# A change to a kernel

A Trainium2 kernel in raw Bass. Each change is traced through the code before it is run; then its result is given, and at the end why.

## The inputs

From the reference program:

~~~python
D_MODEL = 1024
BATCH = 1
SEQ = 128
DEPTH = 2
DEC_BATCH = 1
DEC_SEQ = 128
PAST_LEN = 128
GRID_W = 64
ROPE_BASE = 10000.0
HEAD_DIM = 64
A_HEADS = 6
A_KV_HEADS = 2
A_GROUP = A_HEADS // A_KV_HEADS
WINDOW = 128
WBLK = 128
B_HEADS = 4
NA_KH = 8
NA_KW = 16
C_HEADS = 6
C_Q_RANK = 256
C_KV_RANK = 128
C_NOPE = 64
C_ROPE = 32
C_V = 64
MIX_W = (A_HEADS + B_HEADS + C_HEADS) * HEAD_DIM
IN_WIDTHS = (A_HEADS * HEAD_DIM, A_KV_HEADS * HEAD_DIM, A_KV_HEADS * HEAD_DIM,
             B_HEADS * HEAD_DIM, B_HEADS * HEAD_DIM, B_HEADS * HEAD_DIM,
             C_Q_RANK, C_KV_RANK, C_ROPE)
IN_COLS = sum(IN_WIDTHS)
HEAD_SCALE = HEAD_DIM ** -0.5
C_SCALE = (C_NOPE + C_ROPE) ** -0.5
QBLK = 128
N_EXPERTS = 64
TOP_K = 6
MOE_GROUPS = 8
MOE_TOPK_GROUPS = 4
D_EXPERT = 256
D_SHARED = 256
ROUTED_SCALE = 2.5
MOE_BLK = 128
NEG = -1e30
EPS = 1e-6
kernel_name = "hybrid_dit_prefix_step"
~~~

The reference program's inputs, by name, type and shape:

~~~text
x_prompt: float32 [1, 128, 1024]
x_sample: float32 [1, 128, 1024]
cache_a_k: float32 [1, 2, 128, 2, 64]
cache_a_v: float32 [1, 2, 128, 2, 64]
cache_b_k: float32 [1, 2, 128, 4, 64]
cache_b_v: float32 [1, 2, 128, 4, 64]
cache_c_kv: float32 [1, 2, 128, 128]
cache_c_krope: float32 [1, 2, 128, 32]
c: float32 [1, 1024]
c_ctx: float32 [1024]
norm1_g: float32 [2, 1024]
norm2_g: float32 [2, 1024]
w_ada: float32 [2, 1024, 6144]
b_ada: float32 [2, 6144]
w_in: float32 [2, 1024, 1824]
a_sink: float32 [2, 6]
b_rpb: float32 [2, 4, 15, 31]
c_q_norm_g: float32 [2, 256]
c_w_uq: float32 [2, 256, 576]
c_kv_norm_g: float32 [2, 128]
c_w_ukv: float32 [2, 128, 768]
w_out: float32 [2, 1024, 1024]
router_w: float32 [2, 1024, 64]
router_bias: float32 [2, 64]
exp_w_gate: float32 [2, 64, 1024, 256]
exp_w_up: float32 [2, 64, 1024, 256]
exp_w_down: float32 [2, 64, 256, 1024]
sh_w_gate: float32 [2, 1024, 256]
sh_w_up: float32 [2, 1024, 256]
sh_w_down: float32 [2, 256, 1024]
final_norm_g: float32 [1024]
~~~

## The kernel

This version passes the check below. Parts that the changes do not touch are left out, as marked.

~~~python
from contextlib import ExitStack
import numpy as np
import concourse.bass as bass
from concourse import mybir
F32 = mybir.dt.float32
BF16 = mybir.dt.bfloat16
I32 = mybir.dt.int32
ALU = mybir.AluOpType
ACT = mybir.ActivationFunctionType
AX = mybir.AxisListType
P = 128
DEPTH, D, T = 2, 1024, 128
KD = D // P
NG = 2
# ... lines 15 to 21 left out
O_QA, O_KA, O_VA, O_QB, O_KB, O_VB, O_CQ, O_CKV, O_KR, IN_COLS = OFF
NZ = IN_COLS // 4
HEAD_SCALE = HD ** -0.5
C_SCALE = CD ** -0.5
# ... lines 26 to 29 left out
E, TOP_K, GROUPS, TOP_G, DE = 64, 6, 8, 4, 256
PER = E // GROUPS
ROUTED_SCALE = 2.5
XU = 32
NU = E + XU + 2
FEW = {"S": 1, "D": 2, "Q": 4}
# ... lines 36 to 39 left out
LOOP = 10
# ... lines 41 to 59 left out
    for i, (kind, u) in enumerate(ORDER):
# ... lines 61 to 73 left out
    place, before, holds = [], [], {}
# ... lines 75 to 127 left out
    for kind, u in ORDER:
# ... lines 129 to 133 left out
def backbone(nc, I, consts, skew, rows, O):
    y_prompt, y_sample, new_ak, new_av, new_bk, new_bv, new_ckv, new_kr = O
    ctx = ExitStack()
    with ctx:
# ... lines 138 to 151 left out
        def sem(name):
            return ctx.enter_context(nc.semaphore(name))
        ring_buf = sb("ring", [P, NSLOT * SLOT])
        ring = ring_buf[:].rearrange("p (q w) -> p q w", q=NSLOT)
        xt = sb("xt", [P, KD, NG * T])
# ... lines 157 to 161 left out
        h2 = attn[:, 0:NG * D].rearrange("p (t d) -> p t d", t=NG)
# ... lines 163 to 167 left out
        csilu = sb("csilu", [P, KD, 32])
        ada_sb = sb("ada_sb", [P, 512])
        ctanh = sb("ctanh", [P, NG, KD])
# ... lines 171 to 173 left out
        ms = sb("ms", [P, NG])
        parts = sb("parts", [P, NG, 2])
        rs = sb("rs", [P, NG])
        rdiag = sb("rdiag", [P, NG, T])
        shr = sb("shr", [P, NG * E])
# ... lines 179 to 187 left out
        st = sb("st", [P, 4])
# ... lines 189 to 218 left out
        lg = score_view([NG, E])
        mask = shr[:].rearrange("p (t e) -> p t e", t=NG)
# ... lines 221 to 233 left out
        inr = count_view([E], XU)
# ... lines 235 to 240 left out
        key = list_view([3], E)
        kdiag = list_view([E], E)
        cmpk = list_view([E], E)
        place = list_view([2], E)
        ohr = list_view([E], E)
# ... lines 246 to 256 left out
        sa = moe_view([512])
        ysb = moe_view([D])
        sht = moe_view([2, NG * T])
        shift_rows = kt_buf[:, KEYT * KH * T - NG * D:]
        x1g = kt_buf[:, 0:KD * NG * T].rearrange("p (c n) -> p c n", c=KD)
        last_gains = heads[:, 0:D]
        root = rdiag
# ... lines 264 to 266 left out
        ps = ctx.enter_context(nc.psum_tensor("ps", [P, 8, 512], F32))
        ident = tbl[:, C_ID:C_ID + P]
        xview = ps[:, 0:4, :].rearrange("p b (c n) -> p (b c) n", c=2)
# ... lines 270 to 295 left out
        s_const = sem("s_const")
        s_x = sem("s_x")
        s_vec, s_more_vec = sem("s_vec"), sem("s_more_vec")
        s_small, s_gain, s_router = sem("s_small"), sem("s_gain"), sem("s_router")
        s_skew, s_bias = sem("s_skew"), sem("s_bias")
        s_shift = sem("s_shift")
        s_ring = [sem(f"s_ring{q}") for q in range(NSLOT)]
# ... lines 303 to 322 stand in the diff
            p = PLACE_OF[n]
            return (behind[l] * SLOT // CHUNK + p) % RCH if p < RCH else p
        def last_use(n):
# ... lines 326 to 333 left out
        def down_of(c):
            return chunk(c).rearrange("p (k d) -> p k d", k=2)
# ... lines 336 to 342 left out
        def load_of(part, i, e):
            return LOADS.index((part, i, e))
# ... lines 345 to 400 left out
        def copy_set(eng, n, on_act):
            kind, i = head_sets[n]
            bank = (n + 2) % 6
            scale = 1.0
# ... lines 405 to 411 left out
            else:
                d, at = (P, i) if kind == "q" else (CD, PAIRS + i)
                scale = HEAD_SCALE if kind == "q" else C_SCALE
# ... lines 415 to 422 left out
        def _(sp):
# ... lines 424 to 469 left out
            for l in range(DEPTH):
                w_in, w_out = I["w_in"][l], I["w_out"][l]
                es = entries[l]
                for i, ent in enumerate(es):
# ... lines 474 to 485 left out
                    if i >= NSLOT:
                        before = es[i - NSLOT]
                        if before[0] == "ada":
                            sp.wait_ge(S["ada_mm"], ada_count(before))
                        elif before[0] == "in":
                            sp.wait_ge(S["win_mm"], NWIN * l + before[1] + 1)
                        elif before == ("opening", 2):
                            sp.wait_ge(S["half_mm"], 3)
                        elif before == ("opening", 3):
                            sp.wait_ge(S["half_mm"], 4)
                            sp.wait_ge(S["win_mm"], 2)
                        else:
                            sp.wait_ge(S["win_mm"], before[1])
# ... lines 499 to 521 left out
                        gain_loads(l)
                        attention_loads(l)
                        router_loads(l)
                def load(part, e, c, there):
# ... lines 526 to 534 stand in the diff
                    for g, name in enumerate(("sh_w_gate", "sh_w_up")):
                        sp.dma_start(sh_gate_up[:, g], I[name][l].rearrange("(k p) f -> p k f", p=P)
                                     ).then_inc(s_shared, 16)
                for n in range(AHEAD):
# ... lines 539 to 544 left out
                    if p in (0, 3):
                        before = es[p // 3 - NSLOT]
                        sp.wait_ge(S["ada_mm"] if before[0] == "ada" else S["win_mm"],
# ... lines 548 to 550 left out
                    if p == 6:
                        sp.wait_ge(S["y_mm"], KD * (l + 1))
                    if p == WIDE_C:
                        sp.wait_ge(S["ssq"], 2 * l + 1)
# ... lines 555 to 561 left out
                for i, (kind, u) in enumerate(ORDER):
# ... lines 563 to 579 left out
                    if i == DOWN_LOAD:
# ... lines 581 to 583 left out
                        sp.dma_start(sh_down, I["sh_w_down"][l].rearrange("(k p) d -> p k d", p=P)).then_inc(s_shared, 16)
                    ids = []
                    waited = None
                    for part in PARTS:
                        halved = part == "down" and i == STEPS - 1
                        n = load_of(part, i, 0)
                        for e in range(FEW[kind]):
                            if BEFORE[n + e] is not None:
# ... lines 592 to 594 left out
                                    settle()
                                    waited = (part_b, step_b)
                            c = chunk_of(l, n + e)
# ... lines 598 to 609 stand in the diff
                sp.dma_start(y_prompt[0][:, h * 512:(h + 1) * 512], wide[:, 0, h * 512:(h + 1) * 512]).then_inc(s_y, 16)
                sp.wait_ge(S["fin_a"], h + 1)
                sp.dma_start(y_sample[0][:, h * 512:(h + 1) * 512], wide[:, 1, h * 512:(h + 1) * 512]).then_inc(s_y, 16)
# ... lines 613 to 615 left out
        def _(pool):
            def bias_table(l):
                for h in range(B_H):
                    for r in range(3):
# ... lines 620 to 622 left out
                        src = I["b_rpb"][l, h, rr:rr + 1, :].to_broadcast([GRID_W, RPB_C])
# ... lines 624 to 626 left out
            pool.memset(csilu[:], 0.0).then_inc(s_set, 1)
# ... lines 628 to 631 left out
            pool.dma_start(vec_rows[V_N2:V_QG, 0, :], I["norm2_g"][0].rearrange("(r p) -> r p", p=P)).then_inc(s_more_vec, 16)
            pool.dma_start(vec_rows[V_B:V_N1, 1, :], I["b_ada"][1].rearrange("(r p) -> r p", p=P)).then_inc(s_more_vec, 16)
            pool.dma_start(vec_rows[V_N1:V_N2, 1, :], I["norm1_g"][1].rearrange("(r p) -> r p", p=P)).then_inc(s_more_vec, 16)
            pool.dma_start(vec_rows[V_N2:V_QG, 1, :], I["norm2_g"][1].rearrange("(r p) -> r p", p=P)).then_inc(s_more_vec, 16)
# ... lines 636 to 641 left out
            for l in range(DEPTH):
                pool.wait_ge(S["ms"], 2 * l + 1)
                pool.tensor_tensor(rs[:], ms[:], mhalf[:, 0:NG], ALU.pow).then_inc(S["rs"], 1)
                if l == 0:
                    pool.wait_ge(S["half_mm"], 4)
# ... lines 647 to 674 left out
                pool.tensor_tensor(rs[:], ms[:], mhalf[:, 0:NG], ALU.pow).then_inc(S["rs"], 1)
# ... lines 676 to 679 left out
            pool.tensor_tensor(rs[:], ms[:], mhalf[:, 0:NG], ALU.pow).then_inc(S["rs"], 1)
        @block.tensor
        def _(pe):
# ... lines 683 to 798 left out
            for l in range(DEPTH):
# ... lines 800 to 994 left out
                def norm2_of(k):
# ... lines 996 to 998 left out
                    if k == KD - 1:
                        pe.wait_ge(S["sq"], sq_before(2 * l + 2) + KD)
                        squares_of(KD - 1, 0).then_inc(S["ssq"], 1)
                    pe.wait_ge(S["x1g"], KD * l + k + 1)
# ... lines 1003 to 1005 left out
                    if k == KD - 1:
                        last.then_inc(S["logit"], 1)
                for c in range(KD):
                    if c >= 4:
                        pe.wait_ge(S["x1"], KD * l + c - 3)
                    if c == 0:
                        out_product(1, 0, 4)
                        pe.wait_ge(s_ring[slots[l][("out", 1)]], ring_count(l, ("out", 1)))
                        pe.wait_ge(S["ot_d"], 4 * l + 4)
# ... lines 1015 to 1018 left out
                for t in range(NG):
                    for c in range(KD):
                        pe.matmul(ps[:, 2 + 2 * t + c // 4, (c % 4) * P:(c % 4 + 1) * P], x1g[:, c, t * T:(t + 1) * T],
                                  ident, start=(c % 4 == 0), stop=False, is_transpose=True, skip_group_check=True)
                pe.wait_ge(s_shift, 32 * (l + 1))
                for t in range(NG):
                    pe.wait_ge(S["root"], 2 * l + t + 1)
                    for h in range(2):
                        last = pe.matmul(ps[:, 2 + 2 * t + h, :], root[:, t, :],
                                         shift_rows.rearrange("p (c g n) -> p g c n", c=KD, g=NG)[:, t, 4 * h:4 * h + 4, :],
                                         start=False, stop=True, skip_group_check=True)
                    last.then_inc(S["h2_s"], 1)
                unread(1, 1, 1)
                pe.wait_ge(S["mask"], l + 1)
                pe.matmul(ps[:, 6, 0:E], tbl[:, C_UP:C_UP + P], mask[:, 0, :], start=True, stop=True)
                pe.matmul(ps[:, 6, E:2 * E], tbl[:, C_UP:C_UP + P], mask[:, 1, :], start=True, stop=False)
                pe.matmul(ps[:, 6, E:2 * E], ones[:], mask[:, 0, :], start=False, stop=True)\
                    .then_inc(S["pos_mm"], 1)
                for i in range(NG):
# ... lines 1038 to 1050 stand in the diff
                        last = pe.transpose(ps[0:E, 6, i * T:(i + 1) * T], src, ident)
                    last.then_inc(S["exp_t"], 1)
                def slots_by_unit():
                    pe.wait_ge(S["exp_c"], l + 1)
                    for i in range(4):
                        last = pe.matmul(ps[:, 7, i * E:(i + 1) * E], by_expert[:, i * T:(i + 1) * T], ohr[:],
                                         start=True, stop=True)
                    last.then_inc(S["unit_mm"], 1)
                def shared_gate_up(t):
                    pe.wait_ge(s_shared, 48 * l + 48)
                    pe.wait_ge(S["htn"], l + 1)
# ... lines 1062 to 1065 left out
                def shared_by_feature():
                    for c in range(2):
                        last = pe.transpose(ps[:, 7, c * T:(c + 1) * T], act_[:, 1, c * P:(c + 1) * P], ident)
# ... lines 1069 to 1075 left out
                def count_units():
                    pe.wait_ge(S["nb"], l + 1)
                    pe.matmul(ps[0:XU, 7, 128:128 + 2 * E], nbb[:, 0:XU], tbl[0:E, C_CUM:C_CUM + 2 * E],
                              start=True, stop=True).then_inc(S["cum_mm"], 1)
                def units_by_expert():
                    pe.wait_ge(S["inr"], l + 1)
                    pe.transpose(ps[0:E, 7, 0:XU], inr[:], ident[0:XU, 0:XU]).then_inc(S["one_t"], 1)
# ... lines 1083 to 1090 left out
                def gather(G):
                    pe.wait_ge(S["sel"], G + 1)
                    yield
                    for b in range(2):
                        for c in range(4 * b, 4 * b + 4):
                            for t in range(NG):
                                last = pe.matmul(ps[:, 4 + b, (c % 4) * P:(c % 4 + 1) * P],
                                                 h2[:, t, c * P:(c + 1) * P], pick[:, t, :],
                                                 start=(t == 0), stop=(t == NG - 1))
                        last.then_inc(S["ga" if b == 0 else "gb"], 1)
# ... lines 1101 to 1106 stand in the diff
                                n = load_of(part, i, e)
# ... lines 1108 to 1123 stand in the diff
                    for part, signal, b in (("gate", "gl", 6), ("up", "gu", 7)):
                        if end and b == 7:
                            add_step_before()
                            for _ in range(WARM_LAST):
                                pe.matmul(ps[:, 7, :], ident, tbl[:, 0:512], start=True, stop=True)
# ... lines 1129 to 1138 left out
                        if b == 7 and i == PLAN + 1:
                            pe.wait_ge(S["inr"], l + 1)
# ... lines 1141 to 1144 left out
                        for k in range(KD):
                            if k == 4 and b == 6 and i == 0:
                                pe.wait_ge(S["xgb"], G + 1)
# ... lines 1148 to 1151 left out
                        last.then_inc(S[signal], 1)
                    if i and not end:
# ... lines 1154 to 1156 left out
                    if not end:
                        g = gather(G + 1)
                        next(g)
                        next(g)
                    pe.wait_ge(S["sw"], G + 1)
                    pe.wait_ge(S["a"], J + 1)
                    for t in range(NG):
                        pe.transpose(ps[:, 7, t * T:(t + 1) * T], pickw[:, t, :], ident)
                    for c in range(2):
                        last = pe.transpose(ps[:, 7, 256 + c * P:256 + (c + 1) * P], act_[:, 0, c:DE:2], ident)
                    last.then_inc(S["tt"], 1)
                    if i == 0:
                        slots_by_expert()
                    if not end:
# ... lines 1171 to 1191 stand in the diff
                            count_units()
                        if b == 0 and i == PLAN + 1:
                            units_by_expert()
                        if b == 0 and i == PLAN + 2:
                            slots_beyond()
                        if b == 0 and i == SHARED[0] - 1:
# ... lines 1198 to 1205 stand in the diff
                next(g)
                next(g)
                order_experts()
# ... lines 1209 to 1218 left out
                pe.wait_ge(S["xga"], done + (LOOP + l + 1))
                pe.wait_ge(S["xgb"], done + (LOOP + l + 1))
                pe.wait_ge(S["ya"], done + LOOP)
                pe.wait_ge(S["yb"], done + LOOP)
# ... lines 1223 to 1227 left out
            for i in range(4):
                pe.wait_ge(S["x2"], 4 * (DEPTH - 1) + i + 1)
# ... lines 1230 to 1233 left out
                last.then_inc(S["x2_t"], 1)
        @block.scalar
        def _(act):
# ... lines 1237 to 1241 left out
            def squares(stream, at):
                for i in range(4):
                    act.wait_ge(stream, at + i + 1)
                    act.activation(wide[:].rearrange("p a b -> p (a b)")[:, i * 512:(i + 1) * 512],
                                   xt[:].rearrange("p a b -> p (a b)")[:, i * 512:(i + 1) * 512],
                                   ACT.Square).then_inc(S["sq"], 1)
            act.dma_start(ident, consts[:, C_ID:C_ID + P]).then_inc(s_const, 16)
            act.dma_start(vec_rows[V_C:V_C + KD, 0, :], I["c_ctx"].rearrange("(r p) -> r p", p=P)).then_inc(s_const, 16)
            act.dma_start(vec_rows[V_C + KD:V_B, 0, :], I["c"][0].rearrange("(r p) -> r p", p=P)).then_inc(s_const, 16)
            act.dma_start(vec_rows[V_B:V_N1, 0, :], I["b_ada"][0].rearrange("(r p) -> r p", p=P)).then_inc(s_vec, 16)
# ... lines 1252 to 1262 stand in the diff
            act.dma_start(tbl[:, 0:C_ID], consts[:, 0:C_ID]).then_inc(s_const, 16)
            act.dma_start(tbl[:, C_ID + P:], consts[:, C_ID + P:]).then_inc(s_const, 16)
            done = xdone = 0
            for l in range(DEPTH):
                mod = modl[:, l]
                if l:
                    squares(S["x2"], 4 * (l - 1))
                act.wait_ge(S["hn"], 2 * l + 1)
                act.wait_ge(S["mod"], 2 * l + 1)
                for c in range(4, KD):
                    for g in range(NG):
                        last = act.activation(ht[:, c, g * T:(g + 1) * T], ht[:, c, g * T:(g + 1) * T], ACT.Identity,
                                              scale=gs1[:, c, g:g + 1], bias=mod[:, c, g:g + 1])
                last.then_inc(S["ht_a"], 1)
                act.wait_ge(S["zl_mm"], l + 1)
                for t in range(NG):
                    act.activation(wide[:, t, 0:CQ], ps[:, 4 * t + 3, O_CQ - 3 * NZ:O_CKV - 3 * NZ], ACT.Square,
                                   accum_out=st[:, t:t + 1])
# ... lines 1281 to 1283 left out
                for t in range(NG):
                    act.wait_ge(S["z_mm"] if t == 0 else S["win_mm"], l + 1 if t == 0 else NWIN * (l + 1))
                    act.activation(z[:, t, NZ:2 * NZ], ps[:, 4 * t + 1, 0:NZ], ACT.Copy).then_inc(S["z_a"], 1)
# ... lines 1287 to 1316 left out
                def key_copy(n):
                    act.wait_ge(S["p_t"], NSG * l + n + 1)
                    if n >= 2:
                        act.wait_ge(S["pv"], NPAIR * l + n // 2)
                    act.activation(pt[:, n % 2, :], ps[:, P_BANK[n % 2], :], ACT.Copy).then_inc(S["pt_c"], 1)
                probs(0)
                for n in range(NSG):
                    if n + 1 < NSG:
                        probs(n + 1)
                    if n == 0:
                        act.wait_ge(S["row_t"], l + 1)
                        act.activation(row16, ps[0:16, 6, 0:P], ACT.Copy)
                        for g in range(NG):
                            last = act.activation(row2[:, g * E:(g + 1) * E], ps[0:NG, 6, P:P + E], ACT.Copy,
                                                  scale=ident[0:NG, g:g + 1])
                        last.then_inc(S["row_c"], 1)
                    key_copy(n)
                for c in range(KD):
                    act.wait_ge(S["x1"], KD * l + c + 1)
                    o = (c % 4) * 256
# ... lines 1337 to 1343 stand in the diff
                act.wait_ge(s_out, 96 * (l + 1))
                for t in range(NG):
                    act.wait_ge(S["h2_s"], 2 * l + t + 1)
                    act.activation(h2[:, t, :].rearrange("p (b c a) -> p c a b", b=KD, c=KD),
                                   ps[:, 2 + 2 * t:4 + 2 * t, :].rearrange("p h (c a b) -> p (h c) a b", c=KD // 2, b=KD),
                                   ACT.Copy, scale=rs[:, t:t + 1]).then_inc(S["h2"], 1)
                def copy_second(G):
                    act.wait_ge(S["gb"], G + 1)
                    act.activation(xg[:, 4:8, :].rearrange("p a b -> p (a b)"), ps[:, 5, :], ACT.Copy)\
                        .then_inc(S["xgb"], 1)
                def step(J, G, shared=None, end=False):
                    act.wait_ge(S["gl"], J + 1)
                    if shared is not None:
                        act.wait_ge(S["sh_a"], 2 * l + shared + 1)
                    act.activation(th[:], ps[:, 6, 0:DE], ACT.Tanh, scale=0.5).then_inc(S["th"], 1)
                    act.wait_ge(S["tt"], J + 1)
                    act.activation(sa[:], ps[:, 7, :], ACT.Copy).then_inc(S["sa"], 1)
                    if not end:
                        copy_second(G + 1)
                    if shared is not None:
                        act.wait_ge(S["sh_t"], 2 * l + shared + 1)
# ... lines 1365 to 1370 stand in the diff
                def shared_tanh(t):
                    act.wait_ge(S["sh_mm"], 2 * l + t + 1)
                    act.activation(th[:], ps[:, 7, 0:DE], ACT.Tanh, scale=0.5).then_inc(S["sh_th"], 1)
# ... lines 1374 to 1389 left out
                step(done + (STEPS - 1), done + (STEPS + l), end=True)
                done = done + STEPS
            for h in range(2):
# ... lines 1393 to 1399 stand in the diff
                act.activation(wide[:, 1, h * 512:(h + 1) * 512], wide[:, 1, h * 512:(h + 1) * 512], ACT.Copy,
                               scale=rs[:, 1:2]).then_inc(S["fin_a"], 1)
        @block.vector
        def _(dve):
# ... lines 1404 to 1408 left out
            def mean_square(n, b):
                dve.wait_ge(S["ssq"], n - 1)
                dve.tensor_scalar(ms[:], ps[:, b, 0:4].rearrange("p (g c) -> p g c", g=NG)[:, :, 0], 1.0 / D, EPS,
                                  ALU.mult, ALU.add).then_inc(S["ms"], 1)
            def diagonals(n):
                dve.wait_ge(S["rs"], n)
                for g in range(NG):
                    last = dve.tensor_scalar(rdiag[:, g, :], ident, rs[:, g:g + 1], None, ALU.mult)
                last.then_inc(S["rdiag"], 1)
            def shape(chunks, gs, shift, mod):
                for c in chunks:
                    for g in range(NG):
                        last = dve.tensor_scalar(ht[:, c, g * T:(g + 1) * T], ht[:, c, g * T:(g + 1) * T],
                                                 gs[:, c, g:g + 1], mod[:, shift + c, g:g + 1], ALU.mult, ALU.add)
                return last
# ... lines 1424 to 1437 stand in the diff
            diagonals(1)
            dve.wait_ge(S["open_t"], COLS_TURNED)
            then(dve.tensor_copy(colsl[:], ps[:, 4, 0:DEPTH * P].rearrange("p (l r) -> p l r", l=DEPTH)[:, :, 0:V_ROWS]))
            dve.wait_ge(S["rs_mm"], 1)
            dve.wait_ge(S["xt_c"], 2)
            normed(0, 4, 5)
            normed(4, KD, 5).then_inc(S["hn"], 1)
            def split_modulation(h):
                dve.wait_ge(S["half_mm"], 2 * h + 2)
                dve.tensor_copy(ada_sb[:, h * 256:(h + 1) * 256], ps[:, 7, h * 256:(h + 1) * 256]).then_inc(S["half_d"], 1)
                dve.wait_ge(S["open_t"], HALVES_TURNED + h)
                for s in range(2):
                    lo = KD * s + 4 * h
                    last = dve.tensor_tensor(modl[:, 0, lo:lo + 4, :].rearrange("p (q j) g -> p j q g", q=2),
                                             ps[:, 6, h * 256:(h + 1) * 256].rearrange("p (j q r) -> p j q r", j=2, q=4)
                                             [:, :, 2 * s:2 * s + 2, 0:NG],
                                             colsl[:, 0, V_B + lo:V_B + lo + 4].rearrange("p (q j) -> p j q", q=2)
                                             .unsqueeze(3).to_broadcast([P, 2, 2, NG]), ALU.add)
                last.then_inc(S["half_d"], 1)
                dve.wait_ge(S["half_d"], 2 * h + 2)
# ... lines 1458 to 1465 left out
            split_modulation(1).then_inc(S["mod"], 1)
            def ada_copy(n):
                dve.wait_ge(S["ada_mm"], 3 * (n + 1))
                if n == ada_first[1]:
                    dve.tensor_tensor(ada_sb[:], ps[:, 7, :], ada_sb[:], ALU.add).then_inc(S["ada_c"], 1)
                else:
                    dve.tensor_copy(ada_sb[:], ps[:, 7, :]).then_inc(S["ada_c"], 1)
            def ada_add(n):
                al, third = (ada_late[0] + ada_late[1])[n]
                dve.wait_ge(S["ada_t"], n + 1)
                lo = 16 * third
# ... lines 1477 to 1486 left out
            for l in range(DEPTH):
                mod, cols = modl[:, l], colsl[:, l]
# ... lines 1489 to 1498 left out
                    dve.tensor_copy(ada_sb[:], ps[:, 7, :]).then_inc(S["ada_c"], 1)
# ... lines 1500 to 1506 left out
                def move_z(t, n):
# ... lines 1508 to 1510 left out
                    lo = O_KA if n == 0 else n * NZ
# ... lines 1512 to 1611 left out
                        dve.tensor_copy(shr[:], ps[:, 6, 2 * P:3 * P]).then_inc(S["shr"], 1)
# ... lines 1613 to 1625 left out
                dve.wait_ge(S["ada_add"], ada_first[l] + len(ada_late[l]))
                gains(l, gs2, 32, V_N2)
                for c in range(KD):
                    dve.wait_ge(S["y_mm"], KD * l + c + 1)
# ... lines 1630 to 1634 left out
                    last.then_inc(S["x1"], 1)
                    dve.wait_ge(S["x1"], KD * l + c + 1)
                    for g in range(NG):
                        last = dve.tensor_scalar(x1g[:, c, g * T:(g + 1) * T], xt[:, c, g * T:(g + 1) * T],
                                                 gs2[:, c, g:g + 1], None, ALU.mult)
                    last.then_inc(S["x1g"], 1)
                    if 1 <= c < KD - 1:
                        dve.wait_ge(S["sq"], (KD + 4) * l + c + 1)
                        if c > 1:
                            dve.wait_ge(S["acc"], (KD - 2) * l + c - 1)
                        o = (c % 4) * 256
                        dve.tensor_tensor(wide[:, 0, 0:256], wide[:, 0, 0:256], wide[:, c // 4, o:o + 256], ALU.add)\
                            .then_inc(S["acc"], 1)
                mean_square(2 * l + 2, 0)
                dve.wait_ge(S["rs"], 2 * l + 2)
                dve.wait_ge(S["shr"], l + 1)
                dve.wait_ge(S["logit"], l + 1)
                for t in range(NG):
                    last = dve.scalar_tensor_tensor(lg[:, t, :], ps[:, 1, t * E:(t + 1) * E], rs[:, t:t + 1],
# ... lines 1654 to 1660 stand in the diff
                    for g in range(GROUPS):
                        last = dve.max(top8[:, t, g, :], selv[:, t, g * PER:(g + 1) * PER])
                then(last)
# ... lines 1664 to 1683 left out
                dve.tensor_scalar(mask[:], repl[:], 2.0 * NEG, None, ALU.is_lt).then_inc(S["mask"], 1)
                dve.wait_ge(S["mask"], l + 1)
# ... lines 1686 to 1694 left out
                dve.wait_ge(S["pos_mm"], l + 1)
# ... lines 1696 to 1708 left out
                def weigh(kind, u, G):
                    few, w = FEW[kind], SLOTS[kind]
                    at = wu[:, :, bass.ds(u, few)] if not isinstance(u, int) else wu[:, :, u:u + few]
                    dve.wait_ge(S["sel"], G + 1)
# ... lines 1713 to 1719 left out
                                             ALU.mult, ALU.mult)
                then(last)
                dve.wait_ge(S["cnt_mm"], l + 1)
# ... lines 1723 to 1744 stand in the diff
                then(dve.tensor_scalar(cnt[:], tbl[0:E, C_OVER:C_OVER + 4], cap_e[:, 1:2], None, ALU.is_lt))
                then(dve.tensor_reduce(key[:, 1:2], cnt[:], AX.X, ALU.add))
                dve.tensor_scalar(nbb[:], ones[0:E, :], key[:, 1:2], None, ALU.mult).then_inc(S["nb"], 1)
                def slots_by_expert():
                    dve.wait_ge(S["exp_t"], l + 1)
                    dve.tensor_copy(by_expert[:], ps[0:E, 6, :]).then_inc(S["exp_c"], 1)
                def slots_by_unit():
                    dve.wait_ge(S["unit_mm"], l + 1)
# ... lines 1753 to 1755 left out
                    dve.wait_ge(S["exp_c"], l + 1)
                    dve.tensor_scalar(beyond[:], by_expert[:, 0:2 * T], cap_e[:, 0:1], None, ALU.subtract)
                    dve.wait_ge(S["units"], l + 1)
                def count_units():
                    dve.wait_ge(S["cum_mm"], l + 1)
# ... lines 1761 to 1771 left out
                    dve.tensor_scalar(diag[:, 0:XU], ident[0:XU, 0:XU], uv[:, 2:3], None, ALU.mult)
                    dve.tensor_scalar(diag[:, XU:2 * XU], ident[0:XU, 0:XU], uv[:, 3:4], None, ALU.mult)\
                        .then_inc(S["inr"], 1)
# ... lines 1775 to 1782 left out
                def slots_beyond():
# ... lines 1784 to 1786 left out
                        dve.tensor_tensor(posu[:, t, E:E + XU], ps[:, 7, 256 + t * XU:256 + (t + 1) * XU],
                                          urow[:, 0:XU], ALU.subtract)
                        dve.tensor_copy(wu[:, t, E:E + XU], ps[:, 7, 256 + (2 + t) * XU:256 + (3 + t) * XU])
# ... lines 1790 to 1795 stand in the diff
                        dve.wait_ge(S["sw"], G + 1)
                        choose(kind, u)
                    dve.wait_ge(S["th"], J + 1)
                    dve.scalar_tensor_tensor(a1[:], th[:], 1.0, ps[:, 6, 0:DE], ALU.add, ALU.mult).then_inc(S["cval"], 1)
                    dve.wait_ge(S["cval"], J + 1)
                    dve.wait_ge(S["gu"], J + 1)
                    dve.tensor_tensor(act_[:, 0, :], a1[:], ps[:, 7, 0:DE], ALU.mult).then_inc(S["a"], 1)
                    if kind is not None:
                        copy_first(G + 1)
                    dve.wait_ge(S["tt"], J + 1)
                    if kind is not None:
                        weigh(kind, u, G + 1)
# ... lines 1808 to 1813 stand in the diff
                    if i == PLAN:
                        count_units()
                    if i == PLAN + 1:
# ... lines 1817 to 1820 left out
                    if i == SHARED[0] - 1:
                        dve.wait_ge(S["rs_mm"], 2 * l + 2)
# ... lines 1823 to 1825 left out
                        shape(range(KD), gs2, 24, mod).then_inc(S["htn"], 1)
# ... lines 1827 to 1834 left out
                G = done + (LOOP + l + 1)
                dve.wait_ge(S["gb"], G)
                dve.wait_ge(S["sw"], G)
                choose(*ORDER[LOOP])
                weigh(*ORDER[LOOP], G)
                copy_first(G)
                for i in range(LOOP, STEPS - 1):
# ... lines 1842 to 1866 stand in the diff
            dve.wait_ge(S["rs"], 2 * DEPTH + 1)
            dve.wait_ge(S["x2g"], 4)
            for h in range(2):
                dve.tensor_scalar(wide[:, 0, h * 512:(h + 1) * 512], wide[:, 0, h * 512:(h + 1) * 512], rs[:, 0:1], None,
                                  ALU.mult).then_inc(S["x2g"], 1)
_INS = ["x_prompt", "x_sample", "cache_a_k", "cache_a_v", "cache_b_k", "cache_b_v", "cache_c_kv", "cache_c_krope",
        "c", "c_ctx", "norm1_g", "norm2_g", "w_ada", "b_ada", "w_in", "a_sink", "b_rpb", "c_q_norm_g", "c_w_uq",
        "c_kv_norm_g", "c_w_ukv", "w_out", "router_w", "router_bias", "exp_w_gate", "exp_w_up", "exp_w_down",
# ... lines 1875 to 1894 left out
~~~

## The check

Each version is built for the chip and then run in the instruction-level simulator with its race detector on. The run must end, and the outputs must be finite and agree with the reference within bounds. A version can fail by a data race, a semaphore race, a deadlock, NaN or inf, wrong values, a read of memory that it has not written, or a refusal by the build. The simulator fills memory that was never written with NaN and refuses most reads of bytes that still belong to an earlier tile. The race detector takes semaphore waits and drains, with what follows from them, as order. Queue order serves between TensorE's matmuls and transposes, except in the row-tile case below; on another engine it does not order a compute instruction's write after an earlier compute instruction's read, whatever the distance. It also counts as data races, when nothing orders them, two engines on one PSUM bank and 32-partition quadrant, reads included; two matmuls from different row tiles of one tiling mode into one bank and quadrant; and two Pool instructions in which different Q7 cores both read or both write the same 16 partitions, the cores being counted from each operand's start partition. A wait on an engine's compute instruction covers its earlier compute instructions. Most reads of SBUF or PSUM bytes last written under another tensor's name are refused, padding included.

## Change 1, to the kernel above

~~~diff
--- before.py
+++ after.py
@@ -303,20 +303,21 @@
         s_chunk = [sem(f"s_chunk{c}") for c in range(NCH + ONCE)]
         s_open = {ent: s_chunk[j] for j, ent in enumerate(opening)}
         s_xload = {part: sem(f"s_x_{part}") for part in PARTS}
-        s_shared, s_last = sem("s_shared"), sem("s_last")
+        s_shared = sem("s_shared")
+        s_last = [sem("s_last_half"), sem("s_last_third_quarter")]
         s_out, s_y = sem("s_out"), sem("s_y")
         s_sp = sem("s_sp")
         s_set = sem("s_set")
         s_dve, s_act = sem("s_dve"), sem("s_act")
-        names = ("open_t", "xt_c", "ctanh", "csilu", "half_mm", "half_d", "first_sq", "ada_mm", "ada_c", "ada_t", "ada_add", "win_mm", "mod", "sq", "ssq", "ms", "zl_mm", "rs", "rdiag", "rs_mm",
+        names = ("open_t", "xt_c", "tanh", "csilu", "half_mm", "half_d", "ada_mm", "ada_c", "ada_t", "ada_add", "win_mm", "mod", "sq", "ssq", "ms", "zl_mm", "rs", "rdiag", "rs_mm",
                  "hn", "ht_d", "ht_a", "z_mm", "z_d", "z_a", "stat_d", "stat_a", "stat_r", "lat_d", "kcq_t",
                  "kcq_c", "qkv_mm", "qc_c", "v_mm", "v_c", "kn_mm", "kn_c", "rope", "qk_t", "qk_d", "qk_a", "s_mm", "nmax", "prob", "norm", "p_t", "pt_c",
-                 "pv", "ot_d", "y_mm", "x1", "x1g", "root", "h2_s", "h2", "acc", "row_t", "row_c", "shr_mm", "shr", "logit", "lg", "rtanh",
-                 "mask", "pos_mm", "cnt_mm", "key", "key_mm", "ohr", "exp_t", "exp_c", "xid_mm", "unit_mm", "nb", "cum_mm", "inr",
+                 "pv", "ot_d", "y_mm", "x1", "x1g", "root", "h2_s", "h2", "acc", "row_t", "row_c", "shr_mm", "shr", "logit", "lg",
+                 "mask", "pos_mm", "cnt_mm", "listed", "list_mm", "exp_t", "exp_c", "unit_mm", "nb", "cum_mm", "inr",
                  "one_t", "oneh", "ext_mm", "plan", "more", "units", "sh_mm",
                  "sh_th", "sh_a", "sh_t", "sht_c", "sel", "sw", "ga", "gb", "xga", "xgb", "gl", "gu", "th", "a",
-                 "tt", "sa", "y0", "y1", "ya", "yb", "added", "x2",
-                 "htn", "x2_t", "x2_sq", "x2g", "fin_a", "cval")
+                 "tt", "sa", "y0", "y1", "ya", "yb", "y_third", "yc", "yd", "added", "x2",
+                 "htn", "x2_t", "sq_t", "x2g", "fin_a", "cval")
         S = {n: sem("s_" + n) for n in names}
         block = ctx.enter_context(nc.Block())
         def chunk_of(l, n):
@@ -526,9 +527,9 @@
                     sp.dma_start(chunk(c),
                                  I["exp_w_" + part][l, e, :, :].rearrange("(p k) n -> p (k n)", p=P)
                                  ).then_inc(there, 16)
-                def load_half(e, c, h, there):
-                    sp.dma_start(down_of(c)[:, :, h * 512:(h + 1) * 512],
-                                 I["exp_w_down"][l, e, :, h * 512:(h + 1) * 512].rearrange("(p k) n -> p k n", p=P)
+                def load_columns(e, c, lo, hi, there):
+                    sp.dma_start(down_of(c)[:, :, lo:hi],
+                                 I["exp_w_down"][l, e, :, lo:hi].rearrange("(p k) n -> p k n", p=P)
                                  ).then_inc(there, 16)
                 def attention_done():
                     sp.wait_ge(S["pv"], NPAIR * (l + 1))
@@ -598,12 +599,14 @@
                             if part == "gate":
                                 ids.append(sp.value_load(xexp[0:1, u + e:u + e + 1], min_val=0, max_val=E - 1))
                             if halved:
-                                load_half(ids[e], c, 0, s_last)
+                                load_columns(ids[e], c, 0, 512, s_last[0])
                             else:
                                 load(part, ids[e], c, s_chunk[c])
                         if halved:
                             for e in range(FEW[kind]):
-                                load_half(ids[e], chunk_of(l, n + e), 1, s_chunk[chunk_of(l, n + e)])
+                                load_columns(ids[e], chunk_of(l, n + e), 512, 768, s_last[1])
+                            for e in range(FEW[kind]):
+                                load_columns(ids[e], chunk_of(l, n + e), 768, 1024, s_chunk[chunk_of(l, n + e)])
                 done = done + STEPS
             for h in range(2):
                 sp.wait_ge(S["x2g"], 4 + h + 1)
@@ -1038,13 +1041,13 @@
                     last = pe.matmul(ps[0:E, 7, 0:2], mask[:, i, :], ones[:, 0:2], start=(i == 0), stop=(i == 1))
                 last.then_inc(S["cnt_mm"], 1)
                 def order_experts():
-                    pe.wait_ge(S["key"], l + 1)
+                    pe.wait_ge(S["listed"], 2 * l + 1)
                     pe.matmul(ps[0:E, 7, 64:128], ones[0:E, 0:E], kdiag[:], start=True, stop=True)\
-                        .then_inc(S["key_mm"], 1)
+                        .then_inc(S["list_mm"], 1)
                 def list_experts():
-                    pe.wait_ge(S["ohr"], l + 1)
+                    pe.wait_ge(S["listed"], 2 * l + 2)
                     pe.matmul(ps[0:1, 7, 128:128 + E], tbl[0:E, C_PART:C_PART + 1], ohr[:], start=True, stop=True)\
-                        .then_inc(S["xid_mm"], 1)
+                        .then_inc(S["list_mm"], 1)
                 def slots_by_expert():
                     for i in range(4):
                         src = (pos1 if i < 2 else we)[:, i % 2, :]
@@ -1101,6 +1104,7 @@
                         yield
                 def step(J, G, kind, i, extra=None, end=False):
                     w = SLOTS[kind]
+                    end_adds = False
                     def wait_for(part):
                         if extra is None:
                             for e in range(FEW[kind]):
@@ -1108,16 +1112,25 @@
                                 pe.wait_ge(s_chunk[chunk_of(l, n)], landed(l, n))
                         else:
                             pe.wait_ge(s_xload[part], (extra + 1) * 32)
-                    def add(b, of, signal=False):
-                        pe.wait_ge(S["ya" if b == 0 else "yb"], of)
-                        for c in range(4 * b, 4 * b + 4):
+                    def add(c0, c1):
+                        for c in range(c0, c1):
                             last = pe.matmul(xview[:, c, :], ysb[:, c * P:(c + 1) * P], sa[:, 0:NG * T],
                                              start=(i == 1 and c % 2 == 0), stop=True, skip_group_check=True)
-                            if signal and c % 2 == 1:
+                            if end_adds:
                                 last.then_inc(S["added"], 1)
                     def add_step_before():
-                        add(0, J)
-                        add(1, J)
+                        pe.wait_ge(S["ya"], J)
+                        add(0, 4)
+                        pe.wait_ge(S["yb"], J)
+                        add(4, 8)
+                    def down_columns(b, lo, hi):
+                        for k in range(2):
+                            for e in range(FEW[kind]):
+                                last = pe.matmul(ps[w * e:w * (e + 1), 4 + b, lo:hi],
+                                                 sa[:, 256 + k * P + w * e:256 + k * P + w * (e + 1)],
+                                                 down_of(chunk_of(l, load_of("down", i, e)))[:, k, b * 512 + lo:b * 512 + hi],
+                                                 start=(k == 0), stop=(k == 1))
+                        return last
                     pe.wait_ge(S["xga"], G + 1)
                     if i:
                         pe.wait_ge(S["xgb"], G + 1)
@@ -1171,21 +1184,26 @@
                         next(g)
                     pe.wait_ge(S["sa"], J + 1)
                     if end:
-                        pe.wait_ge(s_last, 16 * FEW[kind] * (l + 1))
-                    else:
+                        end_adds = True
+                        pe.wait_ge(s_last[0], 16 * FEW[kind] * (l + 1))
+                        down_columns(0, 0, 512).then_inc(S["y0"], 1)
+                        pe.wait_ge(S["ya"], J + 1)
+                        add(0, 2)
+                        pe.wait_ge(S["yb"], J + 1)
+                        add(2, 4)
+                        pe.wait_ge(s_last[1], 16 * FEW[kind] * (l + 1))
+                        down_columns(1, 0, 256).then_inc(S["y_third"], 1)
                         wait_for("down")
+                        down_columns(1, 256, 512).then_inc(S["y1"], 1)
+                        pe.wait_ge(S["yc"], l + 1)
+                        add(4, 6)
+                        pe.wait_ge(S["yd"], l + 1)
+                        add(6, 8)
+                        return
+                    wait_for("down")
                     for b in range(2):
-                        if not end:
-                            pe.wait_ge(S["xga" if b == 0 else "xgb"], G + 2)
-                        if end and b == 1:
-                            wait_for("down")
-                        for k in range(2):
-                            for e in range(FEW[kind]):
-                                last = pe.matmul(ps[w * e:w * (e + 1), 4 + b, :],
-                                                 sa[:, 256 + k * P + w * e:256 + k * P + w * (e + 1)],
-                                                 down_of(chunk_of(l, load_of("down", i, e)))[:, k, b * 512:(b + 1) * 512],
-                                                 start=(k == 0), stop=(k == 1))
-                        last.then_inc(S["y0" if b == 0 else "y1"], 1)
+                        pe.wait_ge(S["xga" if b == 0 else "xgb"], G + 2)
+                        down_columns(b, 0, 512).then_inc(S["y0" if b == 0 else "y1"], 1)
                         if b == 0 and i == 0:
                             slots_by_unit()
                         if b == 0 and i == PLAN:
@@ -1198,8 +1216,6 @@
                             spread(2 * l + 2, 7)
                         if b == 0 and i in SHARED[0:2]:
                             shared_by_feature()
-                        if end:
-                            add(b, J + 1, signal=True)
                 unread(1, 1, 3)
                 pe.wait_ge(S["h2"], 2 * l + 2)
                 g = gather(done + l)
@@ -1252,11 +1268,11 @@
             act.dma_start(vec_rows[V_N1:V_N2, 0, :], I["norm1_g"][0].rearrange("(r p) -> r p", p=P)).then_inc(s_vec, 16)
             act.wait_ge(S["open_t"], VEC_TURNED)
             act.activation(ctanh[:].rearrange("p a b -> p (a b)"), ps[:, 6, 0:V_B], ACT.Tanh,
-                           scale=0.5).then_inc(S["ctanh"], 1)
+                           scale=0.5).then_inc(S["tanh"], 1)
             act.wait_ge(s_x, 32)
             for t in range(NG):
                 act.activation(ht[:].rearrange("p a b -> p (a b)")[:, t * D:(t + 1) * D], wide[:, t, :], ACT.Square,
-                               accum_out=st[:, t:t + 1]).then_inc(S["first_sq"], 1)
+                               accum_out=st[:, t:t + 1]).then_inc(S["sq_t"], 1)
             act.wait_ge(S["open_t"], X_TURNED + 1)
             act.activation(xt[:, 4:8, :], xview[:, 4:8, :], ACT.Copy).then_inc(S["xt_c"], 1)
             act.wait_ge(S["half_mm"], 3)
@@ -1337,7 +1353,7 @@
                     act.activation(wide[:, c // 4, o:o + 256], xt[:, c, :], ACT.Square).then_inc(S["sq"], 1)
                 act.wait_ge(S["lg"], 2 * l + 1)
                 act.activation(score[:].rearrange("p a b -> p (a b)"), lg[:].rearrange("p a b -> p (a b)"), ACT.Tanh,
-                               scale=0.5).then_inc(S["rtanh"], 1)
+                               scale=0.5).then_inc(S["tanh"], 1)
                 act.wait_ge(S["lg"], 2 * l + 2)
                 for t in range(NG):
                     act.activation(root[:, t, :], ident, ACT.Copy, scale=root_c[:, t:t + 1]).then_inc(S["root"], 1)
@@ -1365,6 +1381,12 @@
                         act.activation(sht[:, :, shared * T:(shared + 1) * T],
                                        ps[:, 7, 0:2 * T].rearrange("p (c n) -> p c n", c=2), ACT.Copy)\
                             .then_inc(S["sht_c"], 1)
+                    if end:
+                        act.wait_ge(S["y0"], J + 1)
+                        act.activation(ysb[:, 256:512], ps[:, 4, 256:512], ACT.Copy).then_inc(S["yb"], 1)
+                        act.wait_ge(S["y_third"], l + 1)
+                        act.activation(ysb[:, 512:768], ps[:, 5, 0:256], ACT.Copy).then_inc(S["yc"], 1)
+                        return
                     act.wait_ge(S["y1"], J + 1)
                     act.activation(ysb[:, 512:1024], ps[:, 5, :], ACT.Copy).then_inc(S["yb"], 1)
                 copy_second(done + l)
@@ -1393,7 +1415,7 @@
                 act.wait_ge(S["x2_t"], 2 * h + 2)
                 for t in range(NG):
                     act.activation(ht[:, 4 * h + 2 * t:4 * h + 2 * t + 2, :].rearrange("p a b -> p (a b)"),
-                                   ps[:, 4 + 2 * t + h, :], ACT.Square, accum_out=parts[:, t, h:h + 1])                        .then_inc(S["x2_sq"], 1)
+                                   ps[:, 4 + 2 * t + h, :], ACT.Square, accum_out=parts[:, t, h:h + 1])                        .then_inc(S["sq_t"], 1)
             act.wait_ge(S["rs"], 2 * DEPTH + 1)
             for h in range(2):
                 act.wait_ge(S["x2g"], 2 * h + 2)
@@ -1424,14 +1446,14 @@
             def normed(c0, c1, b):
                 rsb = ps[:, b, 256:512].unsqueeze(1).to_broadcast([P, c1 - c0, NG * T])
                 return dve.tensor_tensor(ht[:, c0:c1, :], xt[:, c0:c1, :], rsb, ALU.mult)
-            dve.wait_ge(S["ctanh"], 1)
+            dve.wait_ge(S["tanh"], 1)
             dve.wait_ge(s_set, 5)
             then(dve.scalar_tensor_tensor(ctanh[:].rearrange("p a b -> p (a b)"),
                                           ctanh[:].rearrange("p a b -> p (a b)"), 1.0,
                                           ps[:, 6, 0:V_B], ALU.add, ALU.mult))
             dve.tensor_scalar(csilu[:, :, 0:NG].rearrange("p k g -> p g k"), ctanh[:], 0.5, None, ALU.mult)\
                 .then_inc(S["csilu"], 1)
-            dve.wait_ge(S["first_sq"], 2)
+            dve.wait_ge(S["sq_t"], 2)
             dve.tensor_scalar(ms[:], st[:, 0:NG], 1.0 / D, EPS, ALU.mult, ALU.add).then_inc(S["ms"], 1)
             dve.wait_ge(S["open_t"], X_TURNED)
             dve.tensor_copy(xt[:, 0:4, :], xview[:, 0:4, :]).then_inc(S["xt_c"], 1)
@@ -1654,7 +1676,7 @@
                                                     shr[:, t * E:(t + 1) * E], ALU.mult, ALU.add)
                 last.then_inc(S["lg"], 1)
                 dve.tensor_tensor(root_c[:], ms[:], rs[:], ALU.mult).then_inc(S["lg"], 1)
-                dve.wait_ge(S["rtanh"], l + 1)
+                dve.wait_ge(S["tanh"], l + 2)
                 then(dve.tensor_scalar(score[:], score[:], 0.5, 0.5, ALU.mult, ALU.add))
                 then(dve.tensor_tensor(selv[:], score[:], rbias[:].unsqueeze(1).to_broadcast([P, NG, E]), ALU.add))
                 for t in range(NG):
@@ -1723,22 +1745,22 @@
                 dve.tensor_copy(key[:, 2:3], ps[0:E, 7, 0:1])
                 then(dve.tensor_scalar(key[:, 0:1], ps[0:E, 7, 0:1], float(E), tbl[0:E, C_KEY:C_KEY + 1],
                                        ALU.mult, ALU.add))
-                dve.tensor_scalar(kdiag[:], ident[0:E, 0:E], key[:, 0:1], None, ALU.mult).then_inc(S["key"], 1)
+                dve.tensor_scalar(kdiag[:], ident[0:E, 0:E], key[:, 0:1], None, ALU.mult).then_inc(S["listed"], 1)
                 dve.tensor_copy(wu[:, :, 0:STATIC], we[:, :, 0:STATIC])
-                dve.wait_ge(S["key_mm"], l + 1)
+                dve.wait_ge(S["list_mm"], 2 * l + 1)
                 then(dve.tensor_scalar(cmpk[:], ps[0:E, 7, 64:128], key[:, 0:1], None, ALU.is_gt))
                 then(dve.tensor_reduce(place[:, 0:1], cmpk[:], AX.X, ALU.add))
                 then(dve.tensor_scalar(place[:, 1:2], place[:, 0:1], 1.0, None, ALU.add))
                 dve.tensor_scalar(ohr[:], tbl[0:E, C_PLACE:C_PLACE + E], place[:, 1:2], None, ALU.is_equal)\
-                    .then_inc(S["ohr"], 1)
+                    .then_inc(S["listed"], 1)
                 def copy_first(G):
                     dve.wait_ge(S["ga"], G + 1)
                     dve.tensor_copy(xg[:, 0:4, :].rearrange("p a b -> p (a b)"), ps[:, 4, :]).then_inc(S["xga"], 1)
                 copy_first(done + l)
-                dve.wait_ge(S["xid_mm"], l + 1)
+                dve.wait_ge(S["list_mm"], 2 * l + 2)
                 dve.tensor_copy(xexp[:, 0:E], ps[0:1, 7, 128:128 + E]).then_inc(S["plan"], 1)
                 weigh(*ORDER[0], done + l)
-                dve.wait_ge(S["ohr"], l + 1)
+                dve.wait_ge(S["listed"], 2 * l + 2)
                 then(dve.tensor_tensor(cmpk[:], ohr[:], tbl[0:E, C_CAP:C_CAP + E], ALU.mult))
                 then(dve.tensor_reduce(cap_e[:, 0:1], cmpk[:], AX.X, ALU.add))
                 then(dve.tensor_tensor(cap_e[:, 1:2], key[:, 2:3], cap_e[:, 0:1], ALU.subtract))
@@ -1790,6 +1812,15 @@
                     dve.memset(posu[:, :, E + XU:NU], 0.0)
                     dve.memset(wu[:, :, E + XU:NU], 0.0)
                     dve.tensor_copy(xexp[:, E:E + XU], urow[0:1, XU:2 * XU]).then_inc(S["more"], 1)
+                def add_result(chunks):
+                    for c in chunks:
+                        dve.wait_ge(S["added"], KD * l + c + 1)
+                        for g in range(NG):
+                            last = dve.scalar_tensor_tensor(xt[:, c, g * T:(g + 1) * T], xview[:, c, g * T:(g + 1) * T],
+                                                            mod[:, 40 + c, g:g + 1], xt[:, c, g * T:(g + 1) * T],
+                                                            ALU.mult, ALU.add)
+                        if c % 2 == 1:
+                            last.then_inc(S["x2"], 1)
                 def step(J, G, i, kind=None, u=None):
                     if kind is not None:
                         dve.wait_ge(S["gb"], G + 1)
@@ -1808,6 +1839,13 @@
                     if i == 0:
                         slots_by_expert()
                     dve.wait_ge(S["y0"], J + 1)
+                    if kind is None:
+                        dve.tensor_copy(ysb[:, 0:256], ps[:, 4, 0:256]).then_inc(S["ya"], 1)
+                        add_result(range(4))
+                        dve.wait_ge(S["y1"], J + 1)
+                        dve.tensor_copy(ysb[:, 768:1024], ps[:, 5, 256:512]).then_inc(S["yd"], 1)
+                        add_result(range(4, KD))
+                        return
                     dve.tensor_copy(ysb[:, 0:512], ps[:, 4, :]).then_inc(S["ya"], 1)
                     if i == 0:
                         slots_by_unit()
@@ -1842,25 +1880,16 @@
                     step(done + i, done + (i + l + 1), i, *ORDER[i + 1])
                 step(done + (STEPS - 1), done + (STEPS + l), STEPS - 1)
                 done = done + STEPS
-                for c in range(KD):
-                    if c % 2 == 0:
-                        dve.wait_ge(S["added"], 4 * l + c // 2 + 1)
-                    for g in range(NG):
-                        last = dve.scalar_tensor_tensor(xt[:, c, g * T:(g + 1) * T], xview[:, c, g * T:(g + 1) * T],
-                                                        mod[:, 40 + c, g:g + 1], xt[:, c, g * T:(g + 1) * T],
-                                                        ALU.mult, ALU.add)
-                    if c % 2 == 1:
-                        last.then_inc(S["x2"], 1)
                 dve.wait_ge(S["x2"], 4 * l + 4)
             dve.wait_ge(s_more_vec, 16 * 7)
             def last_gain(t, h):
-                dve.wait_ge(S["x2_sq"], 2 * h + t + 1)
+                dve.wait_ge(S["sq_t"], NG + 2 * h + t + 1)
                 dve.tensor_tensor(wide[:, t, h * 512:(h + 1) * 512], ps[:, 4 + 2 * t + h, :],
                                   last_gains[:, h * 512:(h + 1) * 512], ALU.mult).then_inc(S["x2g"], 1)
             last_gain(0, 0)
             last_gain(1, 0)
             last_gain(0, 1)
-            dve.wait_ge(S["x2_sq"], 4)
+            dve.wait_ge(S["sq_t"], NG + 4)
             then(dve.tensor_reduce(ms[:], parts[:], AX.X, ALU.add))
             dve.tensor_scalar(ms[:], ms[:], 1.0 / D, EPS, ALU.mult, ALU.add).then_inc(S["ms"], 1)
             last_gain(1, 1)
~~~

### Trace

1. The hunks, in order.
   - Semaphores: `s_last` becomes a list of two. `tanh` replaces `ctanh`/`rtanh`, `sq_t` replaces `first_sq`/`x2_sq`, `listed` replaces `key`/`ohr`, and `list_mm` replaces `key_mm`/`xid_mm`. `y_third`, `yc` and `yd` are new.
   - SP: `load_half` becomes `load_columns`. The last step's down weights arrive as columns 0:512, 512:768 and 768:1024.
   - PE: waits are renamed in `order_experts` and `list_experts`. `add` takes a chunk range and increments `added` per chunk when `end_adds` is set. `down_columns` is new, and the `end` branch is rewritten over banks 4, 5 and 0 to 3.
   - ACT: renames, plus an `end` branch that copies half of bank 4 and half of bank 5.
   - DVE: renames. `add_result` moves the x2 update into the last step, and the `kind is None` branch copies the other halves of banks 4 and 5.

2. `tanh`: is the merged count ambiguous? ACT makes it 1 at the opening and l+2 in layer l. DVE waits 1, then l+2. The second increment follows `act.wait_ge(S["lg"], 2 * l + 1)`, and DVE issues that `lg` after its wait for 1. Layer 1's increment likewise needs a later `lg`, so no increment can meet an earlier wait.

3. `sq_t`: two increments at the opening, then four at the tail. DVE waits 2, then `NG + 2 * h + t + 1`, which gives 3, 4, 5 and then 6. All increments are on ACT, and the tail ones depend on `x2_t`, long after the wait for 2. The counts match.

4. `listed`/`list_mm` in layer 0: DVE writes `kdiag`, `listed`=1. PE multiplies, `list_mm`=1. DVE passes that wait and writes `ohr`, `listed`=2. PE lists, `list_mm`=2. Each increment follows the other engine's wait, and layer 1 uses 3 and 4. The exchange is a strict alternation.

5. Down-weight loads. With FEW copies per part, `s_last[0]` and `s_last[1]` each gain 16*FEW per layer, and PE waits for `16 * FEW[kind] * (l + 1)` on each. Those are full counts, so all data of the part has landed, as the Trainium skill's DMA page requires of a completion count. The chunk semaphore still gains 16 per chunk, from columns 768:1024. Columns 0:512, 512:768 and 768:1024 cover all 1024.

6. Operands of the final adds. Chunk c reads `ysb[:, c * P:(c + 1) * P]`.
   - `add(0, 2)` reads 0:256, written by DVE under `ya`.
   - `add(2, 4)` reads 256:512, written by ACT under `yb`.
   - `add(4, 6)` reads 512:768, written by ACT under `yc`.
   - `add(6, 8)` reads 768:1024, written by DVE under `yd`.
   Each has its own wait. `ya` and `yb` still rise once per step and `yc`/`yd` once per layer, so J+1 and l+1 are reachable.

7. Could the end step deadlock? PE raises `y0`. DVE gives `ya` and ACT gives `yb`, PE adds chunks 0 to 3, `added` reaches 8l+4, and DVE's `add_result(range(4))` can finish. PE raises `y_third` and `y1` without needing DVE. ACT gives `yc`, DVE gives `yd`, and PE adds chunks 4 to 7. There is no cycle. `end_adds` is False during `add_step_before`, so `added` gains exactly 8 per layer.

8. Bank 4 after `y0`: who reads it, and in what order? ACT runs `act.wait_ge(S["y0"], J + 1)` and then copies `ps[:, 4, 256:512]`. DVE runs `dve.wait_ge(S["y0"], J + 1)` and then `dve.tensor_copy(ysb[:, 0:256], ps[:, 4, 0:256])`. Both touch bank 4 on all 128 partitions, hence all four quadrants. Does anything order one after the other? ACT's preceding waits in the step are `gl`, `tt` and `y0`. DVE's are `th`, `gu`, `tt` and `y0`. ACT's increment is `yb` and DVE's is `ya`, and neither engine waits on the other's. The only common predecessor is PE's `y0`. Disjoint columns do not help: the Trainium skill's PSUM page says that two engines on one bank and quadrant collide even when both only read and even when their columns differ. The earlier code gave bank 4 to DVE and bank 5 to ACT, so this pair is new.

9. Banks 0 to 3 in the final add. `xview` has two 256-wide chunks per bank, so chunks 0 and 1 share bank 0. `add(0, 2)` increments `added` after chunk 0 (8l+1) and goes straight on to the matmul of chunk 1. DVE's `dve.wait_ge(S["added"], KD * l + c + 1)` passes at 8l+1 for c=0 and reads `xview[:, 0, ...]` in bank 0. PE's write of chunk 1 has no wait for that read. The old code incremented only on odd chunks, which closed the bank first. The same pair recurs at chunks 2/3, 4/5 and 6/7.

10. Bank 5. PE writes columns 0:256 and raises `y_third`, and ACT then reads `ps[:, 5, 0:256]`. PE's next instructions are `wait_for("down")`, which waits only on the DMA semaphores, and `down_columns(1, 256, 512)`, which writes bank 5. No wait for `yc` comes before it, so write and read are unordered. After `y1`, DVE reads `ps[:, 5, 256:512]` with no wait on ACT's `yc`, so a second pair is open there. The fresh `start=True` on columns 256:512 clears only written-bits of finished columns and does not damage the values.

11. Remaining place: `x2` is still raised four times per layer, at c=1, 3, 5 and 7, and `dve.wait_ge(S["x2"], 4 * l + 4)` follows. ACT's later `squares` and the final `x2` waits keep their counts.

12. Ranking. Counts, loads and values trace correctly. The end step of layer 0 first meets the unordered DVE and ACT reads of bank 4, which are open on every schedule because both start from the same `y0`. Next come the bank 0 write against DVE's read, then the bank 5 pairs. The forecast is a reported data race through PSUM bank conflicts.

Verdict before the run: it fails with a data race (chance of passing: 3 in 100).

### Result

The version failed with a data race.

~~~text
PsumBankConflict: PSUM bank conflict (core 0): Activation READ(ps) and the earlier DVE READ(ps) both use PSUM bank 4, partitions 0-31, and nothing orders them: the earlier instruction is DVE instruction #423 and engine Activation is only synchronized with DVE instructions through #422.
Prior Instruction I-10668 : DVE TensorCopy wait:S[s_y0]>=R[DVE_tmp_10635] out=[dt.float32@kt_buf_set+3072:[[4608, 128], [1, 256]]] in=[dt.float32@ps_set+2048:[[4096, 128], [1, 256]]]  update:S[s_ya]++1
Current Instruction I-9431 : ACT Activation wait:S[s_y0]>=R[Activation_tmp_9424] out=[dt.float32@kt_buf_set+3328:[[4608, 128], [1, 256]]] in=[dt.float32@ps_set+2304:[[4096, 128], [1, 256]], 0, 1, 0] func=ActivationFunctionType.Copy  update:S[s_yb]++1
~~~

## Trying a fix

Step 8 found this: the prior DVE #423 copies `ps[:, 4, 0:256]`, the current Activation copies `ps[:, 4, 256:512]`, and Activation knows DVE only through #422. A `ya` wait orders them; steps 9 and 10's bank 0 to 3 and bank 5 pairs need waits too.

~~~diff
--- before.py
+++ after.py
@@ -1195,6 +1195,6 @@
                         down_columns(1, 0, 256).then_inc(S["y_third"], 1)
                         wait_for("down")
+                        pe.wait_ge(S["yc"], l + 1)
                         down_columns(1, 256, 512).then_inc(S["y1"], 1)
-                        pe.wait_ge(S["yc"], l + 1)
                         add(4, 6)
                         pe.wait_ge(S["yd"], l + 1)
@@ -1383,5 +1383,5 @@
                             .then_inc(S["sht_c"], 1)
                     if end:
-                        act.wait_ge(S["y0"], J + 1)
+                        act.wait_ge(S["ya"], J + 1)
                         act.activation(ysb[:, 256:512], ps[:, 4, 256:512], ACT.Copy).then_inc(S["yb"], 1)
                         act.wait_ge(S["y_third"], l + 1)
@@ -1815,5 +1815,5 @@
                 def add_result(chunks):
                     for c in chunks:
-                        dve.wait_ge(S["added"], KD * l + c + 1)
+                        dve.wait_ge(S["added"], KD * l + c // 2 * 2 + 2)
                         for g in range(NG):
                             last = dve.scalar_tensor_tensor(xt[:, c, g * T:(g + 1) * T], xview[:, c, g * T:(g + 1) * T],
~~~

`ya` follows DVE's bank 4 read and implies `y0`. With `yc` awaited before the last columns, ACT's bank 5 read precedes PE's write and, through `y1`, DVE's read. DVE now waits for 8l+2, 4, 6 or 8, so each `xview` bank is finished first. The chain `y0`, `ya`, `yb`, `y_third`, `yc`, `y1`, `yd` has no cycle. An ordering lost in left-out lines of the next layer is the remaining risk. Chance of passing: 88 in 100.

The patched version passed the check.

The pass shows no missing order on the paths that the check's run executed; the patched version was not run on a chip. The `ya` wait cures the reported pair. The other two hunks answer steps 9 and 10, but no run tested either alone. The patch gives up the overlap of the two bank 4 copies, that of ACT's `yc` copy with PE's last columns, and `added`'s release chunk by chunk.

## Why change 1 failed

The deciding rule is the check's: two engines on one PSUM bank and 32-partition quadrant need an order, reads included. Before the change the final step's down product kept that rule by giving bank 4 to DVE under `y0` and bank 5 to ACT under `y1`.

A chip could be harmed too. The Trainium skill's PSUM page reports that overlapping ScalarE and VectorE reads of one bank and quadrant raise `PSUM_COLLISION`, disjoint columns included, and mostly return wrong data. Nothing in the failing version keeps the two reads apart in time; no chip run is shown.

The trace in hindsight. The forecast was right, and step 8 decided it. One phrase in step 8 is false: "The only common predecessor is PE's `y0`". Both engines also wait for `tt` at J+1, and DVE waits for ACT's `th`; none of these orders the two copies, so the finding stands. Step 8's list of DVE's waits is also incomplete: DVE waits for its own `cval` at J+1, which orders nothing against ACT's copy. Step 7's "without needing DVE" is also false as written: before `y_third` PE waits for DVE's `ya` at J+1. DVE raises that `ya` after `y0` without waiting for `y_third` or `y1`, so there is still no cycle.

The failing run settles the bank 4 pair only. The bank 0 to 3 pairs of step 9 and the bank 5 pairs of step 10 were not reported. The patched version leaves none of them open: PE waits for `yc` before its last columns of bank 5, and DVE waits for the even count `KD * l + c // 2 * 2 + 2`. Steps 8 to 10 rest on printed lines. The target `landed(l, n)` of PE's wait for the last columns is left out, so step 5 does not show that wait in full.

To carry over. When a copy out of PSUM is split between ScalarE and VectorE, check that the parts lie in different banks (or quadrants) or that waits or drains order the two reads, since disjoint columns of one bank and quadrant can still collide. When a signal is moved to an earlier chunk, check whether the producer's next write falls in the bank just released.
